# A change to a kernel

A Trainium2 kernel in Tile. Each change is traced through the code before it is run; then its result is given, and at the end why.

## The inputs

From the reference program:

~~~python
D_MODEL = 1024
BATCH = 1
SEQ = 256
DEPTH = 2
N_MIXERS = 2
N_POOL_LAYERS = (DEPTH + 1) // 2
N_ATTN_LAYERS = DEPTH // 2
ALPHA = (2.0 * DEPTH) ** 0.25
BETA = (8.0 * DEPTH) ** -0.25
LN_EPS = 1e-5
POOL_WINDOWS = (2, 4, 8, 16)
N_GROUPS = len(POOL_WINDOWS)
GROUP_W = D_MODEL // N_GROUPS
HEAD_DIM = 64
N_HEADS = D_MODEL // (2 * HEAD_DIM)
V_DIM = 2 * HEAD_DIM
D_ATTN = N_HEADS * V_DIM
Q_BLOCK = 128
NUM_BUCKETS = 32
MAX_EXACT = NUM_BUCKETS // 2
MAX_DISTANCE = 128
D_FF = ((int(math.ceil(8 * D_MODEL / 3)) + 255) // 256) * 256
DEPTH_2 = 1
N_HEADS_A = 8
N_HEADS_B = 8
D_A = N_HEADS_A * HEAD_DIM
D_B = N_HEADS_B * HEAD_DIM
N_IDX_HEADS = 8
IDX_DIM = 64
D_RNN = 512
N_RNN_BLOCKS = 8
RNN_BLOCK = D_RNN // N_RNN_BLOCKS
CONV_WIDTH = 4
LRU_C = 8.0
D_FF_2 = 4 * D_MODEL
MOBA_BLOCK = 256
MOBA_TOPK = 3
DSA_MAX_TOPK = 256
N_BUCKETS = 32
N_BRANCHES = 3
N_ATTN_HEADS = N_HEADS_A + N_HEADS_B
EPS = 1e-6
NEG = -1e30
D_IN = sum(IN_SPLITS)
_drawn_inputs = setup_inputs
def setup_inputs(seed=0):
    out = dict(first_inputs(seed))
    for name, value in second_inputs(seed + 1).items():
        if name != "x":
            out[name + "_2"] = value
    return out
def setup_inputs(seed=0):
    import zlib
    import numpy as np
    out = dict(_drawn_inputs(seed))
    spreads = {}
    factors = {'pool_scale': 4.373, 'subln_g': 5.042, 'b_r_2': 8.0, 'b_i_2': 6.576}
    for name, (base, spread) in spreads.items():
        noise = np.random.default_rng([zlib.crc32(name.encode()), seed]).standard_normal(out[name].shape)
        drawn = base * np.exp(spread * noise) if base else spread * noise
        out[name] = __import__('jax').numpy.asarray(drawn.astype(out[name].dtype))
    for name, factor in factors.items():
        out[name] = (out[name] * factor).astype(out[name].dtype)
    return out
~~~

## The kernel

This version passes the check below. Parts that the changes do not touch are left out, as marked.

~~~python
import math
from contextlib import ExitStack
import numpy as np
import concourse.bass as bass
import concourse.tile as tile
from concourse import mybir
from concourse.masks import make_identity
from concourse._compat import with_exitstack
F32 = mybir.dt.float32
F32R = mybir.dt.float32r
AF = mybir.ActivationFunctionType
ALU = mybir.AluOpType
PSUM = bass.MemoryType.PSUM
P = 128
D = 1024
T = 256
KT = D // P
D_FF = 2816
D_FF_2 = 4096
ALPHA = 4.0 ** 0.25
LN_EPS = 1e-5
EPS = 1e-6
LAMBDA_INIT = 0.8 - 0.6 * math.exp(-0.3)
NEG = -1e30
MARK = -3e38
IDX_SCALE = (8 ** -0.5) * (64 ** -0.5)
GELU_C = math.sqrt(2.0 / math.pi)
WINDOWS = (2, 4, 8, 16)
NREL = 383
W_BUFS = 4
RAW_BUFS = 5
QA, KA, VA, QB, KB, VB, QI, KI, XC, YC, GT = 0, 512, 1024, 1536, 2048, 2560, 3072, 3584, 3656, 4168, 4680
class Stream:
    def __init__(self, nc, pool, units):
        self.nc, self.pool, self.units = nc, pool, units
        self.raw, self.w, self.done = {}, {}, set()
        self.n_dma = self.n_split = self.n_used = 0
    def advance(self, n_dma=None, n_split=None):
        n_dma = 2 * len(self.units) if n_dma is None else n_dma
        n_split = len(self.units) if n_split is None else n_split
        while True:
            if self.n_dma < n_dma and self.n_dma < 2 * self.n_split + RAW_BUFS:
                i = self.n_dma
                src, (n, f) = self.units[i // 2]
                raw = self.pool.tile([P, n // 2, f], F32, tag="raw", name=f"raw{i}", bufs=RAW_BUFS)
# ... lines 46 to 50 left out
            if i < min(self.n_dma // 2, n_split) and (i < W_BUFS or self._free(i)):
                n, f = self.units[i][1]
                wh = self.pool.tile([P, n, f], F32R, tag="wh", name=f"wh{i}", bufs=W_BUFS)
                wl = self.pool.tile([P, n, f], F32R, tag="wl", name=f"wl{i}", bufs=W_BUFS)
                for h in range(2):
                    c = slice(h * (n // 2), (h + 1) * (n // 2))
                    raw = self.raw.pop(2 * i + h)
                    self.nc.scalar.copy(wh[:, c], raw)
                    self.nc.vector.tensor_sub(wl[:, c], raw, wh[:, c].bitcast(F32))
                self.w[i] = (wh, wl)
# ... lines 61 to 63 left out
    def _free(self, i):
        return len(self.done) > i - W_BUFS
    def take(self, n=1):
        out = []
        for _ in range(n):
            i = self.n_used
            assert i in self.w, f"unit {i} not loaded"
            out.append((i,) + self.w[i])
            self.n_used += 1
        return out
    def release(self, *us):
        for u in us:
            self.done.add(u[0])
        self.advance()
class Side:
    def __init__(self):
        self.active = []
    def add(self, gen, delay=0, after=(), first=False):
        self.active.insert(0 if first else len(self.active), [delay, gen, after])
        return gen
    def running(self, gens):
        return any(g in gens for _, g, _ in self.active)
    def tick(self):
        for e in list(self.active):
            if self.running(e[2]):
                continue
            if e[0]:
                e[0] -= 1
            elif next(e[1], self) is self:
                self.active.remove(e)
    def drain(self, *gens):
        while self.active if not gens else self.running(gens):
            self.tick()
@with_exitstack
def model_kernel(ctx: ExitStack, tc: tile.TileContext, a: dict, out: bass.AP, stop=None):
    nc = tc.nc
    sb = ctx.enter_context(tc.tile_pool(name="sb", bufs=1))
    ps = ctx.enter_context(tc.tile_pool(name="ps", bufs=1, space=PSUM))
    dr = ctx.enter_context(tc.tile_pool(name="dr", bufs=1, space=bass.MemoryType.DRAM))
    ctx.enter_context(tc.manual_schedule())
    uid = [0]
    BANKS = {"acc": 4, "mm": 2, "tr": 2}
    BUFS = {"rn": 6, "at": 8, "qk": 6, "gt": 4, "hh": 7, "hl": 7, "sm": 24, "bc": 4}
    def nm(s):
        uid[0] += 1
        return f"{s}_{uid[0]}"
    def bank(tag):
        return ps.tile([P, 512], F32, tag=tag, name=nm(tag), bufs=BANKS[tag])
    def gen(tag="rn", shape=(512,), dt=F32):
        return sb.tile([P] + list(shape), dt, tag=tag, name=nm(tag), bufs=BUFS[tag])
    def small(n):
        return gen("sm", (n,))
    def flat(t_):
        return t_.rearrange("p a b -> p (a b)")
    def pair(b):
        return b.rearrange("p (j c) -> p j c", j=2)
    side = Side()
    xs = [sb.tile([P, D], F32, name=f"x{t}") for t in range(2)]
    x2 = a["x"][0]
    band = [gen("qk", (4, P)) for _ in range(2)]
    tail = gen("qk", (4, 16))[0:16]
    x_tail = [gen("qk")[0:16] for _ in range(2)]
    load = nc.sync.dma_start
    load(xs[0][:, 0:512], x2[0:P, 0:512])
    load(band[0], a["c_band"][:, :, 0:P])
    load(xs[0][:, 512:D], x2[0:P, 512:D])
    def bcast(src, n=D):
        t_ = gen("bc", (n,))
        load(t_, bass.AP(src.tensor, src.offset, [[0, P], [1, n]]))
        return t_
    units = []
    def u_cols(w, c0, n=256):
        units.append((w.rearrange("(k p) f -> p k f", p=P)[:, :, c0:c0 + n], [w.shape[0] // P, n]))
    def u_rows(w, r0):
        units.append((w[r0:r0 + 256].rearrange("(k p) f -> p k f", p=P), [2, D]))
    def u_ffn(mats, down, n_a):
        nch = down.shape[0] // 256
        for c in range(nch):
            for m in mats:
                u_cols(m, c * 256)
            if c == n_a:
                for j in range(n_a):
                    u_rows(down, j * 256)
            elif c > n_a:
                u_rows(down, (c - 1) * 256)
        u_rows(down, (nch - 1) * 256)
# ... lines 150 to 154 left out
        u_cols(a["w_qkv"][0], 1024 + j * 256)
    u_cols(a["w_qkv"][0], 2048 + 768)
    for j in range(4):
        u_rows(a["w_o"][0], j * 256)
    u_ffn([a["w_gate"][1], a["w_up"][1]], a["w_down"][1], 2)
    w_in = a["w_in_2"][0]
    for c0 in (VA, VA + 256, VB, VB + 256):
        u_cols(w_in, c0)
    u_cols(w_in, KI, 72)
    for c0 in (QI, QI + 256, QA, KA, QA + 256, KA + 256, XC, YC, XC + 256, YC + 256, QB, KB, QB + 256, KB + 256):
        u_cols(w_in, c0)
    branches = (a["w_pa_2"][0], a["w_pb_2"][0], a["w_pc_2"][0])
    def u_gate(i, j):
        u_cols(w_in, GT + i * D + j * 256)
    def u_branch(i, j):
        u_cols(branches[i], j * 256)
    for i in (0, 2):
        for j in range(2):
            u_gate(i, j)
            u_branch(i, j)
    u_gate(1, 0)
    u_gate(1, 1)
    for j in range(4):
        if j > 1:
            for i in (0, 2):
                u_gate(i, j)
                u_branch(i, j)
            u_gate(1, j)
        u_branch(1, j)
        if j:
            u_rows(a["w_o_2"][0], (j - 1) * 256)
    u_rows(a["w_o_2"][0], 3 * 256)
    u_ffn([a["w_up_2"][0]], a["w_down_2"][0], 4)
    st = Stream(nc, sb, units)
    pw_raw = [sb.tile([P, 4, 256], F32, tag="raw", name=f"pw{h}", bufs=RAW_BUFS) for h in range(2)]
    pscale = bcast(a["pool_scale"][0])
# ... lines 191 to 194 left out
    load(tail, a["c_band"][112:P, :, P:144])
    for h in range(2):
        load(x_tail[h], x2[112:P, h * 512:(h + 1) * 512])
    ln_gb = bcast(a["ln_mix_g"][0]), bcast(a["ln_mix_b"][0])
    st.advance(3, 0)
    ident = sb.tile([P, P], F32, name="ident")
    make_identity(nc, ident)
    mhalf = sb.tile([P, 1], F32, name="mhalf")
    nc.gpsimd.memset(mhalf, -0.5)
    XTh = sb.tile([P, KT, T], F32R, name="XTh")
    XTl = sb.tile([P, KT, T], F32R, name="XTl")
    def split_from(src, h, l, scale=None):
        if scale is None:
            nc.scalar.copy(h, src)
            nc.vector.tensor_sub(l, src, h.bitcast(F32))
        else:
            nc.scalar.activation(h, src, AF.Copy if isinstance(scale, float) else AF.Identity, scale=scale)
            nc.vector.scalar_tensor_tensor(l, src, scale, h.bitcast(F32), op0=ALU.mult, op1=ALU.subtract)
    def mm3(o, lh, ll, rh, rl, first, last):
        nc.tensor.matmul(o, lhsT=lh, rhs=rh, start=first, stop=False)
        nc.tensor.matmul(o, lhsT=lh, rhs=rl, start=False, stop=False)
        nc.tensor.matmul(o, lhsT=ll, rhs=rh, start=False, stop=last)
    def proj_a(o, t, u):
        _, wh, wl = u
        s = slice(t * P, (t + 1) * P)
        for k in range(KT):
            mm3(o, XTh[:, k, s], XTl[:, k, s], wh[:, k], wl[:, k], k == 0, k == KT - 1)
    def proj_b(u, xT=None, n=256):
        _, wh, wl = u
        b = bank("mm")
        o = pair(b)
        nk = wh.shape[1]
        for j in range((n + P - 1) // P):
            m = min(P, n - j * P)
            c = slice(j * P, j * P + m)
            for k in range(nk):
                x_h, x_l = (XTh[:, k], XTl[:, k]) if xT is None else (xT[k // 2][0][:, k % 2], xT[k // 2][1][:, k % 2])
                mm3(o[:m, j], wh[:, k, c], wl[:, k, c], x_h, x_l, k == 0, k == nk - 1)
            if xT is None or j:
                side.tick()
        return b
    def down(acc, t, parts, first, last, halves=(0, 1)):
        s = slice(t * P, (t + 1) * P)
        for h in halves:
            c = slice(h * 512, (h + 1) * 512)
            for i, ((hh, hl), (_, wh, wl)) in enumerate(parts):
                for k in range(2):
                    mm3(acc[t][h], hh[:, k, s], hl[:, k, s], wh[:, k, c], wl[:, k, c],
                        first and i == 0 and k == 0, last and i == len(parts) - 1 and k == 1)
        if len(halves) == 2:
            side.tick()
    def accs():
        return [[bank("acc") for _ in range(2)] for _ in range(2)]
    def hidden():
        return gen("hh", (2, 256), F32R), gen("hl", (2, 256), F32R)
    def rsqrt(v, eps=None):
        n = v.shape[-1]
        if eps is not None:
            r = small(n)
            nc.vector.tensor_scalar_add(r, v, eps)
            v = r
        r2 = small(n)
        nc.gpsimd.tensor_tensor(r2, v, mhalf.to_broadcast([P, n]) if n > 1 else mhalf, ALU.pow)
        return r2
    HALF = (slice(0, 512), slice(512, 1024))
    def x_transposed(src, t, h):
        b = bank("tr")
        for k in range(4):
            nc.tensor.transpose(b[:, k * P:(k + 1) * P], src[:, k * P:(k + 1) * P], ident)
        s = slice(t * P, (t + 1) * P)
        split_from(b.rearrange("p (k c) -> p k c", k=4), XTh[:, 4 * h:4 * h + 4, s], XTl[:, 4 * h:4 * h + 4, s])
    def residual(t, acc, alpha, sums=None, squares=None):
        x = xs[t]
        for h, c in enumerate(HALF):
            if alpha is None:
                nc.vector.tensor_add(x[:, c], x[:, c], acc[h])
            else:
                nc.vector.scalar_tensor_tensor(x[:, c], x[:, c], alpha, acc[h], op0=ALU.mult, op1=ALU.add,
                                               accum_out=sums[:, h:h + 1])
            if squares is not None:
                square(x[:, c], squares[:, h:h + 1])
    def square(x, acc_col, bias=0.0):
        nc.scalar.activation(gen(), x, AF.Square, bias=bias, scale=1.0 / 32.0, accum_out=acc_col)
    def ln(t, acc, g, b):
# ... lines 279 to 293 left out
    def rms_apply(t, ss, g):
        v = small(1)
        nc.vector.tensor_scalar(v, ss[:, 0:1], ss[:, 1:2], EPS, op0=ALU.add, op1=ALU.add)
        rstd = rsqrt(v)
        y = [gen(), gen()]
        for h, c in enumerate(HALF):
            nc.vector.scalar_tensor_tensor(y[h], xs[t][:, c], rstd, g[:, c], op0=ALU.mult, op1=ALU.mult)
        return y
    def end_ln(t, acc, gb):
        ln(t, acc[t], *gb)
        yield
        for h, c in enumerate(HALF):
            x_transposed(xs[t][:, c], t, h)
    def end_ln_rms(t, acc, gb, g):
        ss = small(2)
        ln(t, acc[t], *gb)
        for h, c in enumerate(HALF):
            square(xs[t][:, c], ss[:, h:h + 1])
        y = rms_apply(t, ss, g)
        yield
        for h in range(2):
            x_transposed(y[h], t, h)
    def end_rms(t, acc, g):
        ss = small(2)
        residual(t, acc[t], None, squares=ss)
        y = rms_apply(t, ss, g)
        yield
        for h in range(2):
            x_transposed(y[h], t, h)
    def end_out(t, acc, g):
        ss = small(2)
        residual(t, acc[t], None, squares=ss)
        y = rms_apply(t, ss, g)
        for h, c in enumerate(HALF):
            nc.sync.dma_start(out[0][t * P:(t + 1) * P, c], y[h])
        yield
# ... lines 330 to 352 left out
        def transposed(mid, cs, t):
            tb = bank("tr")
            for i in range(2 * len(cs)):
                nc.tensor.transpose(tb[:, i * P:(i + 1) * P], mid[:, i * P:(i + 1) * P], ident)
            s = slice(t * P, (t + 1) * P)
            for i, c in enumerate(cs):
                split_from(tb[:, i * 256:(i + 1) * 256].rearrange("p (k c) -> p k c", k=2),
                           hT[c][0][:, :, s], hT[c][1][:, :, s])
# ... lines 361 to 403 left out
        def post_a(b):
            s, m = gen(shape=(256,)), gen(shape=(256,))
            nc.scalar.activation(s, b[:, 0:256], AF.Silu)
            nc.vector.tensor_mul(m, s, b[:, 256:512])
            return m
        def gate_b(b):
            s = gen()
            nc.scalar.activation(s, b, AF.Silu)
            return s
        def post_b(s, b):
            nc.vector.tensor_mul(s, s, b)
            return s
        return ffn(2, D_FF // 256, 2, post_a, gate_b, post_b, end, pending, aside=aside)
    R0 = dr.tile([24, NREL], F32, name="R0")
    Rd = dr.tile([24, P, NREL], F32, name="Rd")
    Rd_ap = Rd[:]
    nlam = sb.tile([P, 1], F32, name="nlam")
    sg = sb.tile([P, 1], F32, name="sg")
# ... lines 422 to 424 left out
    def load_small():
        load(tbl[0:32, 0:8], a["rel_table"])
        load(tbl[0:32, 8:24], a["rel_bias_2"])
        nc.gpsimd.memset(tbl[32:33, :], NEG)
        load(oh, a["c_onehot"])
        lp = a["lam_p"][0]
        load(lamb, bass.AP(lp.tensor, lp.offset, [[0, P], [1, 256]]))
        load(sg, a["subln_g"].rearrange("a v -> v a"))
    def position_bias():
        rb = bank("tr")
        nc.tensor.matmul(rb[:24, :NREL], lhsT=tbl, rhs=oh, start=True, stop=True)
        R = gen("gt", (NREL,))[:24]
# ... lines 437 to 447 left out
    def spread_bias(h0):
        load(Rd[h0:h0 + 4], R0[h0:h0 + 4][:, None, :].to_broadcast([4, P, NREL]))
    def load_bias(h0):
        bt = sb.tile([P, 4, T], F32, tag="bias", name=nm("bias"), bufs=2)
        load(bt, bass.AP(Rd_ap.tensor, Rd_ap.offset + h0 * P * NREL + 127, [[NREL - 1, P], [P * NREL, 4], [1, T]]))
        return bt
    pw = sb.tile([P, 8, 256], F32R, tag="wh", name="pw", bufs=W_BUFS).bitcast(F32)
# ... lines 455 to 478 left out
    def end_pool(t, pb):
        ln(t, pb, *ln_gb)
        yield
        for h, c in enumerate(HALF):
            x_transposed(xs[t][:, c], t, h)
# ... lines 484 to 492 left out
    def dump():
        next(pending, None)
        for t in range(2):
            nc.sync.dma_start(out[0][t * P:(t + 1) * P], xs[t])
# ... lines 497 to 499 left out
    def load_ln(g, b):
        gb1.append((bcast(g), bcast(b)))
    pending = swiglu(lambda t, acc: end_ln(t, acc, gb1[-1]), pending, {
        2: load_small, 3: lambda: load_ln(a["ln_ffn_g"][0], a["ln_ffn_b"][0]), 4: position_bias,
        5: lambda: spread_bias(0), 6: lambda: spread_bias(4)})
    if stop == "ffn0":
        return dump()
    def v_proj(v, n, pending):
        us = st.take(n)
        for t in range(2):
            if t:
                next(pending, None)
            for j0 in range(0, n, 2):
                b = bank("mm")
                js = range(j0, min(j0 + 2, n))
                for j in js:
                    proj_a(b[:, (j - j0) * 256:(j - j0 + 1) * 256], t, us[j])
                    if t:
                        st.release(us[j])
                nc.scalar.copy(v[t][:, j0 * 256:js[-1] * 256 + 256], b[:, 0:256 * len(js)])
    def v_last(v):
        u = st.take()[0]
        b = bank("mm")
        for t in range(2):
            proj_a(b[:, t * 256:(t + 1) * 256], t, u)
            if t:
                for i in range(2):
                    nc.scalar.copy(v[i][:, 768:1024], b[:, i * 256:(i + 1) * 256])
            side.tick()
        st.release(u)
    def proj_t():
        u = st.take()[0]
        b = proj_b(u)
        o = gen("qk", (2, 256))
        nc.scalar.copy(flat(o), b)
        st.release(u)
        return o
    SPAN = (slice(0, P), slice(P, 3 * P))
    def softmax_start(qT, kT, j, bias_of):
        bs = [bank("acc") for _ in range(2)]
        for t in range(2):
            for c in range(2):
                r = slice(c * 64, (c + 1) * 64)
                nc.tensor.matmul(bs[c][:, SPAN[t]], lhsT=qT[r, j, t * P:(t + 1) * P], rhs=kT[r, j, 0:P * (t + 1)],
                                 start=True, stop=True)
        nmx, sm = small(4), small(4)
        s = [gen("at", (384,)), gen("at", (384,))]
        for t in range(2):
            for c in range(2):
                i = 2 * t + c
                nc.vector.tensor_tensor_reduce(s[c][:, SPAN[t]], bs[c][:, SPAN[t]], bias_of(c, t), scale=-0.125,
                                               scalar=3e38, op0=ALU.add, op1=ALU.min, accum_out=nmx[:, i:i + 1])
            for c in range(2):
                i = 2 * t + c
                nc.scalar.activation(s[c][:, SPAN[t]], s[c][:, SPAN[t]], AF.Exp, bias=nmx[:, i:i + 1], scale=-1.0,
                                     accum_out=sm[:, i:i + 1])
        return s, sm
    def transpose3(src):
        tb = bank("tr")
        for k in range(3):
            nc.tensor.transpose(tb[:, k * P:(k + 1) * P], src[:, k * P:(k + 1) * P], ident)
        o = gen("at", (384,))
        nc.scalar.copy(o, tb[:, 0:384])
        return o
    def diff_head(qT, kT, j, head, hT, v, bias):
        (p0, p1), sm = softmax_start(qT, kT, j, lambda c, t: bias[head // 4][:, head % 4, P - t * P:T])
        yield
        rc, nr = small(4), small(2)
        nc.vector.reciprocal(rc, sm)
        nc.vector.tensor_scalar_mul(nr, rc.rearrange("p (t c) -> p c t", c=2)[:, 1], nlam)
        for t in range(2):
            nc.vector.tensor_scalar_mul(p0[:, SPAN[t]], p0[:, SPAN[t]], rc[:, 2 * t:2 * t + 1])
            nc.vector.scalar_tensor_tensor(p0[:, SPAN[t]], p1[:, SPAN[t]], nr[:, t:t + 1], p0[:, SPAN[t]],
                                           op0=ALU.mult, op1=ALU.add)
        yield
        aT = transpose3(p0)
        yield
        ob = bank("acc")
        vc = slice(head * P, (head + 1) * P)
        nc.tensor.matmul(ob[:, 0:P], lhsT=aT[:, 0:P], rhs=v[0][:, vc], start=True, stop=True)
        nc.tensor.matmul(ob[:, P:2 * P], lhsT=aT[:, P:2 * P], rhs=v[0][:, vc], start=True, stop=False)
        nc.tensor.matmul(ob[:, P:2 * P], lhsT=aT[:, 2 * P:3 * P], rhs=v[1][:, vc], start=False, stop=True)
        ss, ms = small(2), small(2)
        o = gen("at", (256,))
        for t in range(2):
            nc.scalar.activation(o[:, t * P:(t + 1) * P], ob[:, t * P:(t + 1) * P], AF.Square, accum_out=ss[:, t:t + 1])
        yield
        nc.vector.tensor_scalar(ms, ss, 1.0 / 128.0, LN_EPS, op0=ALU.mult, op1=ALU.add)
        rstd = rsqrt(ms)
        for t in range(2):
            c = slice(t * P, (t + 1) * P)
            nc.vector.tensor_scalar_mul(o[:, c], ob[:, c], rstd[:, t:t + 1])
        yield
        tb = bank("tr")
        for t in range(2):
            c = slice(t * P, (t + 1) * P)
            nc.tensor.transpose(tb[:, c], o[:, c], ident)
        split_from(tb[:, 0:256], hT[0][:, j], hT[1][:, j], sg)
    bias = [load_bias(0), load_bias(4)]
    v = [gen("bc", (D,)) for _ in range(2)]
    v_proj(v, 3, pending)
    hts = []
    heads = []
    for j in range(4):
        qT, kT = proj_t(), proj_t()
        hts.append(hidden())
        for i in range(2):
            heads.append(side.add(diff_head(qT, kT, i, 2 * j + i, hts[j], v, bias), 2 * i if j < 3 else i))
    v_last(v)
    gb = bcast(a["ln_mix_g"][1]), bcast(a["ln_mix_b"][1])
    parts = list(zip(hts, st.take(4)))
    acc = [[bank("mm"), bank("mm")], None]
    for j in range(2):
        down(acc, 0, parts[j:j + 1], j == 0, False)
    side.drain(*heads[:6])
    down(acc, 0, parts[2:3], False, False)
    side.drain()
    acc[1] = [bank("acc"), bank("acc")]
    down(acc, 1, parts[:1], True, False)
    st.release(parts[0][1])
    pending = finish_layer(acc, lambda t, acc: end_ln(t, acc, gb), parts[3:], parts[1:])
    if stop == "attn":
        return dump()
    cw = sb.tile([P, 4, 4], F32, name="cw")
    par = sb.tile([P, 4, 4], F32, name="par")
    nbri = sb.tile([P, 2, 4], F32, name="nbri")
    sp8 = sb.tile([P, 3, 4], F32, name="sp8")
    def load_rnn():
        def vec4(w):
            return w.rearrange("(c p) -> p c", p=P)
        for i in range(4):
            load(cw[:, i], vec4(a["conv_w_2"][0, i]))
        for i, n_ in enumerate(("conv_b_2", "b_r_2", "b_i_2", "lru_lambda_2")):
            load(par[:, i], vec4(a[n_][0]))
    def rnn_params():
        nc.vector.tensor_scalar_mul(nbri, par[:, 1:3], -1.0)
        lam = par[:, 3]
        nl, ab, e, z, z2, ser = (small(4) for _ in range(6))
        nc.vector.tensor_scalar_mul(nl, lam, -1.0)
        nc.vector.tensor_tensor(ab, lam, nl, ALU.min)
        nc.scalar.activation(e, ab, AF.Exp)
        nc.vector.tensor_scalar_add(z, e, 2.0)
        nc.vector.reciprocal(z, z)
        nc.vector.tensor_mul(z, z, e)
        nc.vector.tensor_mul(z2, z, z)
        nc.vector.tensor_scalar(ser, z2, 1.0 / 17.0, 1.0 / 15.0, op0=ALU.mult, op1=ALU.add)
        for d in (13, 11, 9, 7, 5, 3, 1):
            nc.vector.tensor_mul(ser, ser, z2)
            nc.vector.tensor_scalar_add(ser, ser, 1.0 / d)
        nc.vector.tensor_mul(ser, ser, z)
        nc.vector.tensor_scalar(nl, nl, 0.0, None, op0=ALU.max)
        nc.vector.scalar_tensor_tensor(sp8[:, 0], ser, 2.0, nl, op0=ALU.mult, op1=ALU.add)
        nc.vector.tensor_scalar_mul(sp8[:, 1], sp8[:, 0], -8.0)
        nc.vector.tensor_scalar_mul(sp8[:, 2], sp8[:, 0], -16.0)
        nc.vector.tensor_scalar_mul(sp8[:, 0], sp8[:, 0], 8.0)
    rg = []
    pending = swiglu(lambda t, acc: end_ln_rms(t, acc, gb1[-1], rg[0]), pending, {
        2: load_rnn, 3: lambda: load_ln(a["ln_ffn_g"][1], a["ln_ffn_b"][1]),
        4: lambda: rg.append(bcast(a["norm_mix_g_2"][0])), 5: lambda: spread_bias(8), 6: lambda: spread_bias(12),
        7: lambda: spread_bias(16), 8: lambda: spread_bias(20), 9: rnn_params})
    if stop == "ffn1":
        return dump()
    bias_a = [load_bias(8), load_bias(12)]
    v = [gen("bc", (D,)) for _ in range(2)]
    v_proj(v, 4, pending)
    wri = gen("bc", (2, 4, P))
    nc.gpsimd.memset(wri, 0.0)
    for i, n_ in enumerate(("w_r_2", "w_i_2")):
        w = a[n_][0].rearrange("(c two) p d -> two p c d", two=2)
        for q in range(2):
            load(wri[q * 64:(q + 1) * 64, i, :, q * 64:(q + 1) * 64], w[q])
    u = st.take()[0]
    kb_ = proj_b(u, n=72)
    kwT = gen("at", (T,))
    kiT = gen("at", (T,))
    nc.scalar.copy(kwT[:72], kb_[:72, 0:T])
    nc.scalar.copy(kiT[0:64], kb_[:64, 0:T])
    load(kiT[64:128], kwT[0:64])
    st.release(u)
    qiT = [proj_t(), proj_t()]
    wi = sb.tile([P, 2, 8], F32, name="wi")
    wks = [sb.tile([P, P * (t + 1)], F32, name=f"wk{t}") for t in range(2)]
    def indexer():
        tb = bank("tr")
        for t in range(2):
            nc.tensor.transpose(tb[:, t * P:t * P + 72], kwT[:72, t * P:(t + 1) * P], ident[:72, :72])
        for t in range(2):
            nc.vector.tensor_copy(wi[:, t], tb[:, t * P + 64:t * P + 72])
        yield
        for t in range(2):
            nk = P * (t + 1)
            sc = gen("at", (T,))[:, 0:nk]
            for hp in range(4):
                sv = [bank("acc")[:, 0:nk] for _ in range(2)]
                rl = [gen("at", (T,))[:, 0:nk] for _ in range(2)]
                qv = qiT[hp // 2]
                for c in range(2):
                    r = slice(c * 64, (c + 1) * 64)
                    nc.tensor.matmul(sv[c], lhsT=qv[r, hp % 2, t * P:(t + 1) * P], rhs=kiT[r, 0:nk],
                                     start=True, stop=True)
                for c in range(2):
                    nc.scalar.activation(rl[c], sv[c], AF.Relu)
                    w = wi[:, t, 2 * hp + c:2 * hp + c + 1]
                    if hp == 0 and c == 0:
                        nc.vector.tensor_scalar_mul(sc, rl[c], w)
                    else:
                        nc.vector.scalar_tensor_tensor(sc, rl[c], w, sc, op0=ALU.mult, op1=ALU.add)
                if hp % 2:
                    yield
            nc.vector.tensor_scalar_mul(sc, sc, IDX_SCALE)
            nc.gpsimd.affine_select(wks[t], sc, pattern=[[-1, nk]], compare_op=ALU.is_ge, fill=NEG, base=t * P,
                                    channel_multiplier=1)
    bias0 = []
    bias_b = {}
    def select_keys():
        for t in range(2):
            wk = wks[t]
            for r in range(8):
                m8 = small(8)
                nc.vector.max(m8, wk)
                nc.vector.match_replace(wk, m8, wk, MARK)
                if r % 4 == 3 or (t and r % 2):
                    yield
            nc.vector.tensor_scalar(wk, wk, MARK, 8.0 * NEG, op0=ALU.not_equal, op1=ALU.mult)
    def mask_bias(j):
        bias_b[j] = load_bias(16 + 4 * j)
        if not j:
            bias0.append(gen("bc", (8, P)))
        yield
        yield
        nc.vector.tensor_tensor(bias0[0][:, 4 * j:4 * j + 4], bias_b[j][:, :, P:T],
                                wks[0][:, None, :].to_broadcast([P, 4, P]), ALU.add)
        yield
        nc.vector.tensor_tensor(bias_b[j], bias_b[j], wks[1][:, None, :].to_broadcast([P, 4, T]), ALU.add)
    ycT = [hidden(), hidden()]
    def recurrent(j, xr, y):
        xc, rg_, ig, tt, av = (gen(shape=(2, T)) for _ in range(5))
        for i in range(2):
            c = 2 * j + i
            xp = xr[:, i]
            nc.vector.tensor_scalar(xc[:, i], xp, cw[:, 3, c:c + 1], par[:, 0, c:c + 1], op0=ALU.mult, op1=ALU.add)
            for w in range(1, 4):
                nc.vector.scalar_tensor_tensor(xc[:, i, w:], xp[:, :T - w], cw[:, 3 - w, c:c + 1], xc[:, i, w:],
                                               op0=ALU.mult, op1=ALU.add)
            yield
        gbk = [bank("tr"), bank("tr")]
        for gi, dst in enumerate((rg_, ig)):
            for i in range(2):
                c = 2 * j + i
                nc.tensor.matmul(gbk[gi][:, i * T:(i + 1) * T], lhsT=wri[:, gi, c], rhs=xc[:, i], start=True, stop=True)
                nc.scalar.activation(dst[:, i], gbk[gi][:, i * T:(i + 1) * T], AF.Exp, bias=nbri[:, gi, c:c + 1],
                                     scale=-1.0)
        yield
        for dst in (rg_, ig):
            nc.vector.tensor_scalar(dst, dst, 1.0, 1e18, op0=ALU.add, op1=ALU.min)
        nc.vector.tensor_mul(tt, rg_, ig)
        nc.vector.reciprocal(tt[:, 0], tt[:, 0])
        yield
        nc.vector.reciprocal(tt[:, 1], tt[:, 1])
        nc.vector.tensor_mul(av, tt, rg_)
        yield
        nc.vector.tensor_mul(rg_, tt, ig)
        nc.vector.tensor_mul(ig, av, xc)
        for i in range(2):
            c = 2 * j + i
            nc.scalar.activation(tt[:, i], rg_[:, i], AF.Tanh, scale=sp8[:, 0, c:c + 1])
            nc.scalar.activation(av[:, i], rg_[:, i], AF.Exp, scale=sp8[:, 1, c:c + 1])
            nc.scalar.activation(xc[:, i], rg_[:, i], AF.Exp, scale=sp8[:, 2, c:c + 1])
        yield
        nc.vector.scalar_tensor_tensor(tt, xc, 1.0, tt, op0=ALU.add, op1=ALU.mult)
        nc.vector.tensor_scalar_max(tt, tt, 1e-30)
        nc.scalar.activation(tt, tt, AF.Sqrt)
        y2 = xc
        nc.vector.tensor_mul(y2, y, y)
        yield
        nc.vector.tensor_mul(ig, ig, tt)
        hs = rg_
        for i in range(2):
            nc.vector.tensor_tensor_scan(hs[:, i], av[:, i], ig[:, i], 0.0, ALU.mult, ALU.add)
        yield
        nc.vector.tensor_scalar(y2, y2, 0.044715, 1.0, op0=ALU.mult, op1=ALU.add)
        nc.vector.tensor_mul(y2, y2, y)
        nc.scalar.activation(y2, y2, AF.Tanh, scale=GELU_C)
        yield
        nc.vector.scalar_tensor_tensor(y, y2, 1.0, y, op0=ALU.add, op1=ALU.mult)
        nc.vector.tensor_mul(y, y, hs)
        split_from(y, *ycT[j], 0.5)
    def head_pair(qT, kT, j, pr, b0, b1, v0, yT):
        p, sm = softmax_start(qT, kT, j, lambda c, t: (b0, b1)[t](2 * pr + c))
        yield
        rc = small(4)
        nc.vector.reciprocal(rc, sm)
        for t in range(2):
            for c in range(2):
                nc.vector.tensor_scalar_mul(p[c][:, SPAN[t]], p[c][:, SPAN[t]], rc[:, 2 * t + c:2 * t + c + 1])
        yield
        yield
        pT = [transpose3(p[c]) for c in range(2)]
        yield
        yield
        ob = bank("acc")
        for k in range(2):
            for c in range(2):
                r = slice(c * 64, (c + 1) * 64)
                vc = slice(v0 + (2 * pr + c) * 64, v0 + (2 * pr + c + 1) * 64)
                q = slice(k * P, T)
                nc.tensor.matmul(ob[r, q], lhsT=v[k][:, vc], rhs=pT[c][:, (0, T)[k]:(T, 384)[k]],
                                 start=k == 0, stop=k == 1, skip_group_check=True)
        split_from(ob[:, 0:T], yT[0][:, pr % 2], yT[1][:, pr % 2])
    yaT = [hidden(), hidden()]
    ybT = []
    ind = side.add(indexer())
    ma, d = [], []
    def heads_of(pairs, j, qT, kT, b0, b1, v0, yT, after=()):
        for i in range(2):
            g = head_pair(qT, kT, i, 2 * j + i, b0, b1, v0, yT)
            pairs.append(side.add(g, 0 if j else 3 * i, pairs[i:i + 1] if j else after, True))
    def moba(j):
        heads_of(ma, j, proj_t(), proj_t(), lambda h: bias_a[j][:, h % 4, P:T], lambda h: bias_a[j][:, h % 4], 0, yaT[j])
    def dsa(j, after):
        heads_of(d, j, proj_t(), proj_t(), lambda h: bias0[0][:, h], lambda h: bias_b[j][:, h % 4], 512, ybT[j], after)
    moba(0)
    sel = side.add(select_keys(), after=[ind])
    moba(1)
    xr, y = proj_t(), proj_t()
    rec = side.add(recurrent(0, xr, y), after=[sel])
    xr, y = proj_t(), proj_t()
    side.add(recurrent(1, xr, y), after=[rec])
    masks = [side.add(mask_bias(j), after=[sel] + ma[2 * j:2 * j + 2], first=True) for j in range(2)]
    ybT.extend((hidden(), hidden()))
    dsa(0, masks[:1])
    dsa(1, ())
    def gate():
        u = st.take()[0]
        b = proj_b(u)
        g = gen("gt")
        nc.scalar.activation(g, b, AF.Tanh, scale=0.5)
        st.release(u)
        return g
    def branch(g, yT):
        u = st.take()[0]
        b = proj_b(u, yT)
        nc.vector.scalar_tensor_tensor(g, g, 1.0, b, op0=ALU.add, op1=ALU.mult)
        st.release(u)
    m = []
    for j in range(2):
        g = gate()
        branch(g, yaT)
        m.append(g)
    for j in range(2):
        g = gate()
        branch(g, ycT)
        nc.vector.tensor_add(m[j], m[j], g)
    gbs = [gate(), gate()]
    side.drain()
    rg2 = bcast(a["norm_mlp_g_2"][0])
    acc = None
    prev = None
    late = []
    for j in range(4):
        if j < 2:
            mj, g = m[j], gbs[j]
        else:
            mj = gate()
            branch(mj, yaT)
            g = gate()
            branch(g, ycT)
            nc.vector.tensor_add(mj, mj, g)
            g = gate()
        branch(g, ybT)
        nc.vector.tensor_add(mj, mj, g)
        if acc is None:
            acc = accs()
        if j:
            u = st.take()[0]
            down(acc, 0, [(prev, u)], j == 1, False)
            if j == 3:
                late.append((prev, u))
            else:
                down(acc, 1, [(prev, u)], j == 1, False)
                st.release(u)
        prev = hidden()
        split_from(mj, flat(prev[0]), flat(prev[1]), 0.5)
    late.append((prev, st.take()[0]))
    pending = finish_layer(acc, lambda t, acc: end_rms(t, acc, rg2), late[-1:], late)
    if stop == "mix":
        return dump()
    rg3 = []
    def post(b):
        s = gen()
        nc.scalar.activation(s, b, AF.Relu)
        nc.vector.tensor_mul(s, s, b)
        return s
    ffn(1, D_FF_2 // 256, 4, post, post, None, lambda t, acc: end_out(t, acc, rg3[0]), pending,
        aside={5: lambda: rg3.append(bcast(a["final_norm_g_2"]))})
_INS = ['x', 'pool_w', 'pool_scale', 'w_qkv', 'w_o', 'lam_p', 'subln_g', 'rel_table', 'w_gate', 'w_up', 'w_down',
        'ln_mix_g', 'ln_mix_b', 'ln_ffn_g', 'ln_ffn_b', 'rel_bias_2', 'norm_mix_g_2', 'w_in_2', 'conv_w_2',
# ... lines 897 to 900 left out
    tt = np.arange(T)
    for g, win in enumerate(WINDOWS):
        cnt = np.minimum(tt + 1, win)
        src, dst = tt[:, None], tt[None, :]
# ... lines 905 to 918 left out
def build(inputs, stop=None):
    import concourse.bacc as _bacc
    nc = _bacc.Bacc("TRN2", target_bir_lowering=False, num_devices=1)
    arrays, args = {}, {}
    for name, v in [(n, inputs[n]) for n in _INS] + list(_constants().items()):
        v = np.ascontiguousarray(v)
        arrays[f"in_{name}_dram"] = v
        args[name] = nc.dram_tensor(f"in_{name}_dram", v.shape, mybir.dt.from_np(v.dtype), kind="ExternalInput").ap()
    out = nc.dram_tensor("out_0_dram", (1, T, D), F32, kind="ExternalOutput").ap()
    with tile.TileContext(nc) as tc:
        model_kernel(tc, args, out, stop)
    return nc, arrays
def kernel(**inputs):
    from concourse.bass_utils import run_bass_kernel_spmd as _run
    nc, arrays = build(inputs)
    r = _run(nc, [arrays], core_ids=[0])
    return r.results[0]["out_0_dram"]
~~~

## The check

Each version is built for the chip and then run in the instruction-level simulator with its race detector on. The run must end, and the outputs must be finite and agree with the reference within bounds. A version can fail by a data race, a semaphore race, a deadlock, NaN or inf, wrong values, a read of memory that it has not written, or a refusal by the build. The simulator fills memory that was never written with NaN and refuses most reads of bytes that still belong to an earlier tile. Tile gives a tile its slot at its first write; tiles of one tag take their slots in the order in which the code first writes them, while other ready work may be reordered; a deadlock over slots is found when the kernel is built.

## Change 1, to the kernel above

~~~diff
--- before.py
+++ after.py
@@ -103,7 +103,7 @@
     ctx.enter_context(tc.manual_schedule())
     uid = [0]
     BANKS = {"acc": 4, "mm": 2, "tr": 2}
-    BUFS = {"rn": 6, "at": 8, "qk": 6, "gt": 4, "hh": 7, "hl": 7, "sm": 24, "bc": 4}
+    BUFS = {"rn": 8, "at": 6, "qk": 6, "gt": 4, "hh": 7, "hl": 7, "sm": 14, "bc": 4}
     def nm(s):
         uid[0] += 1
         return f"{s}_{uid[0]}"
@@ -161,19 +161,19 @@
     for c0 in (VA, VA + 256, VB, VB + 256):
         u_cols(w_in, c0)
     u_cols(w_in, KI, 72)
-    for c0 in (QI, QI + 256, QA, KA, QA + 256, KA + 256, XC, YC, XC + 256, YC + 256, QB, KB, QB + 256, KB + 256):
+    for c0 in (QI, QI + 256, QA, KA, QA + 256, KA + 256, XC, XC + 256, YC, YC + 256, QB, KB, QB + 256, KB + 256):
         u_cols(w_in, c0)
     branches = (a["w_pa_2"][0], a["w_pb_2"][0], a["w_pc_2"][0])
     def u_gate(i, j):
         u_cols(w_in, GT + i * D + j * 256)
     def u_branch(i, j):
         u_cols(branches[i], j * 256)
+    u_gate(1, 0)
+    u_gate(1, 1)
     for i in (0, 2):
         for j in range(2):
             u_gate(i, j)
             u_branch(i, j)
-    u_gate(1, 0)
-    u_gate(1, 1)
     for j in range(4):
         if j > 1:
             for i in (0, 2):
@@ -201,6 +201,10 @@
     make_identity(nc, ident)
     mhalf = sb.tile([P, 1], F32, name="mhalf")
     nc.gpsimd.memset(mhalf, -0.5)
+    one = sb.tile([P, 1], F32, name="one")
+    nc.gpsimd.memset(one, 1.0)
+    tiny = sb.tile([P, 1], F32, name="tiny")
+    nc.gpsimd.memset(tiny, 1e-30)
     XTh = sb.tile([P, KT, T], F32R, name="XTh")
     XTl = sb.tile([P, KT, T], F32R, name="XTl")
     def split_from(src, h, l, scale=None):
@@ -535,7 +539,7 @@
         st.release(u)
         return o
     SPAN = (slice(0, P), slice(P, 3 * P))
-    def softmax_start(qT, kT, j, bias_of):
+    def softmax(qT, kT, j, bias_of, out):
         bs = [bank("acc") for _ in range(2)]
         for t in range(2):
             for c in range(2):
@@ -549,11 +553,14 @@
                 i = 2 * t + c
                 nc.vector.tensor_tensor_reduce(s[c][:, SPAN[t]], bs[c][:, SPAN[t]], bias_of(c, t), scale=-0.125,
                                                scalar=3e38, op0=ALU.add, op1=ALU.min, accum_out=nmx[:, i:i + 1])
+        yield
+        for t in range(2):
             for c in range(2):
                 i = 2 * t + c
                 nc.scalar.activation(s[c][:, SPAN[t]], s[c][:, SPAN[t]], AF.Exp, bias=nmx[:, i:i + 1], scale=-1.0,
                                      accum_out=sm[:, i:i + 1])
-        return s, sm
+        out.extend((s, sm))
+        yield
     def transpose3(src):
         tb = bank("tr")
         for k in range(3):
@@ -562,8 +569,9 @@
         nc.scalar.copy(o, tb[:, 0:384])
         return o
     def diff_head(qT, kT, j, head, hT, v, bias):
-        (p0, p1), sm = softmax_start(qT, kT, j, lambda c, t: bias[head // 4][:, head % 4, P - t * P:T])
-        yield
+        sx = []
+        yield from softmax(qT, kT, j, lambda c, t: bias[head // 4][:, head % 4, P - t * P:T], sx)
+        (p0, p1), sm = sx
         rc, nr = small(4), small(2)
         nc.vector.reciprocal(rc, sm)
         nc.vector.tensor_scalar_mul(nr, rc.rearrange("p (t c) -> p c t", c=2)[:, 1], nlam)
@@ -622,7 +630,6 @@
         return dump()
     cw = sb.tile([P, 4, 4], F32, name="cw")
     par = sb.tile([P, 4, 4], F32, name="par")
-    nbri = sb.tile([P, 2, 4], F32, name="nbri")
     sp8 = sb.tile([P, 3, 4], F32, name="sp8")
     def load_rnn():
         def vec4(w):
@@ -632,7 +639,6 @@
         for i, n_ in enumerate(("conv_b_2", "b_r_2", "b_i_2", "lru_lambda_2")):
             load(par[:, i], vec4(a[n_][0]))
     def rnn_params():
-        nc.vector.tensor_scalar_mul(nbri, par[:, 1:3], -1.0)
         lam = par[:, 3]
         nl, ab, e, z, z2, ser = (small(4) for _ in range(6))
         nc.vector.tensor_scalar_mul(nl, lam, -1.0)
@@ -718,7 +724,7 @@
                 m8 = small(8)
                 nc.vector.max(m8, wk)
                 nc.vector.match_replace(wk, m8, wk, MARK)
-                if r % 4 == 3 or (t and r % 2):
+                if t or r % 2:
                     yield
             nc.vector.tensor_scalar(wk, wk, MARK, 8.0 * NEG, op0=ALU.not_equal, op1=ALU.mult)
     def mask_bias(j):
@@ -732,70 +738,81 @@
         yield
         nc.vector.tensor_tensor(bias_b[j], bias_b[j], wks[1][:, None, :].to_broadcast([P, 4, T]), ALU.add)
     ycT = [hidden(), hidden()]
-    def recurrent(j, xr, y):
-        xc, rg_, ig, tt, av = (gen(shape=(2, T)) for _ in range(5))
-        for i in range(2):
-            c = 2 * j + i
-            xp = xr[:, i]
-            nc.vector.tensor_scalar(xc[:, i], xp, cw[:, 3, c:c + 1], par[:, 0, c:c + 1], op0=ALU.mult, op1=ALU.add)
-            for w in range(1, 4):
-                nc.vector.scalar_tensor_tensor(xc[:, i, w:], xp[:, :T - w], cw[:, 3 - w, c:c + 1], xc[:, i, w:],
-                                               op0=ALU.mult, op1=ALU.add)
-            yield
-        gbk = [bank("tr"), bank("tr")]
-        for gi, dst in enumerate((rg_, ig)):
+    def recurrent(xr, y):
+        xc, r, u, (tt0, a0) = ([gen(shape=(2, T)) for _ in range(2)] for _ in range(4))
+        for j in range(2):
             for i in range(2):
                 c = 2 * j + i
-                nc.tensor.matmul(gbk[gi][:, i * T:(i + 1) * T], lhsT=wri[:, gi, c], rhs=xc[:, i], start=True, stop=True)
-                nc.scalar.activation(dst[:, i], gbk[gi][:, i * T:(i + 1) * T], AF.Exp, bias=nbri[:, gi, c:c + 1],
-                                     scale=-1.0)
-        yield
-        for dst in (rg_, ig):
-            nc.vector.tensor_scalar(dst, dst, 1.0, 1e18, op0=ALU.add, op1=ALU.min)
-        nc.vector.tensor_mul(tt, rg_, ig)
-        nc.vector.reciprocal(tt[:, 0], tt[:, 0])
-        yield
-        nc.vector.reciprocal(tt[:, 1], tt[:, 1])
-        nc.vector.tensor_mul(av, tt, rg_)
-        yield
-        nc.vector.tensor_mul(rg_, tt, ig)
-        nc.vector.tensor_mul(ig, av, xc)
-        for i in range(2):
-            c = 2 * j + i
-            nc.scalar.activation(tt[:, i], rg_[:, i], AF.Tanh, scale=sp8[:, 0, c:c + 1])
-            nc.scalar.activation(av[:, i], rg_[:, i], AF.Exp, scale=sp8[:, 1, c:c + 1])
-            nc.scalar.activation(xc[:, i], rg_[:, i], AF.Exp, scale=sp8[:, 2, c:c + 1])
-        yield
-        nc.vector.scalar_tensor_tensor(tt, xc, 1.0, tt, op0=ALU.add, op1=ALU.mult)
-        nc.vector.tensor_scalar_max(tt, tt, 1e-30)
-        nc.scalar.activation(tt, tt, AF.Sqrt)
-        y2 = xc
-        nc.vector.tensor_mul(y2, y, y)
-        yield
-        nc.vector.tensor_mul(ig, ig, tt)
-        hs = rg_
-        for i in range(2):
-            nc.vector.tensor_tensor_scan(hs[:, i], av[:, i], ig[:, i], 0.0, ALU.mult, ALU.add)
-        yield
-        nc.vector.tensor_scalar(y2, y2, 0.044715, 1.0, op0=ALU.mult, op1=ALU.add)
-        nc.vector.tensor_mul(y2, y2, y)
-        nc.scalar.activation(y2, y2, AF.Tanh, scale=GELU_C)
-        yield
-        nc.vector.scalar_tensor_tensor(y, y2, 1.0, y, op0=ALU.add, op1=ALU.mult)
-        nc.vector.tensor_mul(y, y, hs)
-        split_from(y, *ycT[j], 0.5)
+                nc.scalar.activation(xc[j][:, i], xr[j][:, i], AF.Identity, bias=par[:, 0, c:c + 1],
+                                     scale=cw[:, 3, c:c + 1])
+        yield
+        for j in range(2):
+            for i in range(2):
+                c = 2 * j + i
+                for w in range(1, 4):
+                    nc.vector.scalar_tensor_tensor(xc[j][:, i, w:], xr[j][:, i, :T - w], cw[:, 3 - w, c:c + 1],
+                                                   xc[j][:, i, w:], op0=ALU.mult, op1=ALU.add)
+                yield
+        yield
+        for j in range(2):
+            for gi, dst in enumerate((r[j], u[j])):
+                b = bank("tr")
+                for i in range(2):
+                    c = 2 * j + i
+                    nc.tensor.matmul(b[:, i * T:(i + 1) * T], lhsT=wri[:, gi, c], rhs=xc[j][:, i], start=True,
+                                     stop=True)
+                    nc.scalar.activation(dst[:, i], b[:, i * T:(i + 1) * T], AF.Sigmoid, bias=par[:, 1 + gi, c:c + 1])
+                yield
+        for j in range(2):
+            nc.vector.tensor_mul(u[j], u[j], xc[j])
+        av = [a0, r[0]]
+        th, e2 = [tt0, xc[0]], xc
+        for j in range(2):
+            for i in range(2):
+                c = 2 * j + i
+                z = r[j][:, i]
+                nc.scalar.activation(e2[j][:, i], z, AF.Exp, scale=sp8[:, 2, c:c + 1])
+                nc.scalar.activation(th[j][:, i], z, AF.Tanh, scale=sp8[:, 0, c:c + 1])
+                nc.scalar.activation(av[j][:, i], z, AF.Exp, scale=sp8[:, 1, c:c + 1])
+                yield
+            nc.vector.scalar_tensor_tensor(th[j], e2[j], 1.0, th[j], op0=ALU.add, op1=ALU.mult)
+        y2 = [xc[1], r[1]]
+        for j in range(2):
+            nc.scalar.activation(y2[j], y[j], AF.Square)
+            nc.scalar.activation(y2[j], y2[j], AF.Identity, scale=0.044715, bias=one)
+        yield
+        for j in range(2):
+            nc.vector.tensor_mul(y2[j], y2[j], y[j])
+        for j in range(2):
+            nc.scalar.activation(th[j], th[j], AF.Sqrt, bias=tiny)
+        yield
+        for j in range(2):
+            nc.vector.tensor_mul(u[j], u[j], th[j])
+            nc.scalar.activation(y2[j], y2[j], AF.Tanh, scale=GELU_C)
+        for j in range(2):
+            for i in range(2):
+                nc.vector.tensor_tensor_scan(th[j][:, i], av[j][:, i], u[j][:, i], 0.0, ALU.mult, ALU.add)
+        yield
+        for j in range(2):
+            nc.vector.scalar_tensor_tensor(y[j], y2[j], 1.0, y[j], op0=ALU.add, op1=ALU.mult)
+            nc.vector.tensor_mul(y[j], y[j], th[j])
+        yield
+        for j in range(2):
+            nc.scalar.activation(ycT[j][0], y[j], AF.Copy, scale=0.5)
+        yield
+        for j in range(2):
+            nc.vector.scalar_tensor_tensor(ycT[j][1], y[j], 0.5, ycT[j][0].bitcast(F32), op0=ALU.mult, op1=ALU.subtract)
     def head_pair(qT, kT, j, pr, b0, b1, v0, yT):
-        p, sm = softmax_start(qT, kT, j, lambda c, t: (b0, b1)[t](2 * pr + c))
-        yield
+        sx = []
+        yield from softmax(qT, kT, j, lambda c, t: (b0, b1)[t](2 * pr + c), sx)
+        p, sm = sx
         rc = small(4)
         nc.vector.reciprocal(rc, sm)
         for t in range(2):
             for c in range(2):
                 nc.vector.tensor_scalar_mul(p[c][:, SPAN[t]], p[c][:, SPAN[t]], rc[:, 2 * t + c:2 * t + c + 1])
         yield
-        yield
         pT = [transpose3(p[c]) for c in range(2)]
-        yield
         yield
         ob = bank("acc")
         for k in range(2):
@@ -805,7 +822,10 @@
                 q = slice(k * P, T)
                 nc.tensor.matmul(ob[r, q], lhsT=v[k][:, vc], rhs=pT[c][:, (0, T)[k]:(T, 384)[k]],
                                  start=k == 0, stop=k == 1, skip_group_check=True)
-        split_from(ob[:, 0:T], yT[0][:, pr % 2], yT[1][:, pr % 2])
+        h, l = yT[0][:, pr % 2], yT[1][:, pr % 2]
+        nc.scalar.copy(h, ob[:, 0:T])
+        yield
+        nc.vector.tensor_sub(l, ob[:, 0:T], h.bitcast(F32))
     yaT = [hidden(), hidden()]
     ybT = []
     ind = side.add(indexer())
@@ -813,7 +833,7 @@
     def heads_of(pairs, j, qT, kT, b0, b1, v0, yT, after=()):
         for i in range(2):
             g = head_pair(qT, kT, i, 2 * j + i, b0, b1, v0, yT)
-            pairs.append(side.add(g, 0 if j else 3 * i, pairs[i:i + 1] if j else after, True))
+            pairs.append(side.add(g, 2 if j else 4 * i, pairs[i:i + 1] if j else after, True))
     def moba(j):
         heads_of(ma, j, proj_t(), proj_t(), lambda h: bias_a[j][:, h % 4, P:T], lambda h: bias_a[j][:, h % 4], 0, yaT[j])
     def dsa(j, after):
@@ -821,10 +841,9 @@
     moba(0)
     sel = side.add(select_keys(), after=[ind])
     moba(1)
-    xr, y = proj_t(), proj_t()
-    rec = side.add(recurrent(0, xr, y), after=[sel])
-    xr, y = proj_t(), proj_t()
-    side.add(recurrent(1, xr, y), after=[rec])
+    xr = proj_t(), proj_t()
+    y = proj_t(), proj_t()
+    side.add(recurrent(xr, y))
     masks = [side.add(mask_bias(j), after=[sel] + ma[2 * j:2 * j + 2], first=True) for j in range(2)]
     ybT.extend((hidden(), hidden()))
     dsa(0, masks[:1])
@@ -842,6 +861,7 @@
         nc.vector.scalar_tensor_tensor(g, g, 1.0, b, op0=ALU.add, op1=ALU.mult)
         st.release(u)
     m = []
+    gbs = [gate(), gate()]
     for j in range(2):
         g = gate()
         branch(g, yaT)
@@ -850,7 +870,6 @@
         g = gate()
         branch(g, ycT)
         nc.vector.tensor_add(m[j], m[j], g)
-    gbs = [gate(), gate()]
     side.drain()
     rg2 = bcast(a["norm_mlp_g_2"][0])
     acc = None
~~~

### Trace

1. The diff, in order.
 - BUFS: `rn` 6→8, `at` 8→6, `sm` 24→14; `gt` stays 4.
 - Units: XC, YC reordered to `XC, XC + 256, YC, YC + 256`; `u_gate(1, 0)` and `u_gate(1, 1)` move before the `(0, 2)` gates.
 - New [P,1] tiles `one` and `tiny`; `nbri` removed.
 - `softmax_start` becomes the generator `softmax`, with a yield before the Exp; `diff_head` and `head_pair` use it.
 - `select_keys` yields more often.
 - `recurrent` handles both halves with eight `rn` tiles, Sigmoid gates and one `tr` bank at a time.
 - `head_pair` defers `tensor_sub(l, ...)`; `heads_of` delays change.
 - `recurrent` is added once, without `after`.
 - `gbs = [gate(), gate()]` moves ahead of the `m` loops.

2. Space, printed tiles, bytes per partition: xs 8192, XT 16384, raw 20480, wh and wl 65536, bias 8192, rn 16384, at 6·1536 = 9216, qk 12288, gt 8192, hh and hl 28672, bc 16384, ident 512, wks 1536, sm 14·32 = 448, other small ones about 416. The sum is about 212832 against 208 KiB = 212992, the usable size that the Trainium skill's SBUF page gives approximately. Growth over the passing code is 4096 − 3072 − 320 − 32 + 64 = 736. The tiles `tbl`, `oh` and `lamb` are allocated in lines left out, so the total cannot be finished. No refusal follows from the printed lines.

3. Units against takes. New take order: xr takes XC and XC+256, y takes YC and YC+256; this matches the unit order. Then `gbs` takes gates (1,0) and (1,1), now first; then for i=0, j=0,1: gate, branch; then the same for i=2. This matches. The later loop (j=2: gates and branches 0 and 2, gate 1, branch 1, then w_o rows) is unchanged. No weight is swapped.

4. `at` with 6 slots, diff heads. Per head: n1 takes 2 (`s`), n3 drops p1, n4 takes aT and drops p0, n5 takes o and drops aT, n7 ends. Four ticks pass per j; starts fall at ticks 5, 7, 9, 11, 13, 15, 17, 18. A middle odd tick peaks at 4, an even tick at 5. At tick 18 the head begun at 17 holds 2, the one at 15 holds 1, the one at 13 holds 1, and the new head adds 2: 6. Every tile to be reused has its last reader earlier in the code. This holds.

5. `at` in the second phase. kiT, sc and rl×2 make 4. Ticks 1–4 run the indexer's first four steps inside `moba(0)`. At tick 5 head 0 takes 2, then the indexer takes rl×2 while holding kiT and sc: 6. At tick 6 sc goes. Head 1 (delay 4) starts at tick 9, when head 0 holds its two pT: 4. The later pairs (starts 13, 17) repeat that 4. It fits exactly.

6. `qk` with 6 slots. qi ends at tick 5, moba(0)'s pair at tick 9 and moba(1)'s at tick 17. At tick 16 the live ones are moba(1) 2, xr 2 and y 2. dsa(0) writes its first tile after tick 18. `recurrent` starts at tick 17; xr's last read is in its fifth step, tick 21, and dsa(1) writes after ticks 22 and 24. Enough slots remain.

7. `rn` in `recurrent`: 2·4 = 8 tiles, all from one call, with no other `rn` user until it ends. Reuse: `av[1]` is r[0], written by half 1's Exp after half 0's reads of r[0]. `th[1]` is xc[0], whose last read as e2[0] is the stt for j=0, earlier in the code. `y2[0]` is xc[1], read as e2[1] by the stt for j=1 before `AF.Square` writes it. `y2[1]` is r[1], last read by the z activations. The order closes.

8. The maths. Sigmoid with `par[:, 1 + gi]` gives r and the input gate directly, so dropping `nbri` leaves no reader. The scan gets a and u·xc·sqrt, as before. `bias=tiny` replaces the floor by an added 1e-30. `one` and `tiny` are written by memset near the start. The gelu factor is 1 + 0.044715·y², as before.

9. Masks. `mask_bias(0)` runs from tick 19, after select_keys ends at 18. `load_bias(16)` needs one of 2 bias slots; `bias_a[0]` had its last read in head 1's first step, tick 9. `mask_bias(1)` starts at tick 23, after `bias_a[1]`'s last read at 17; dsa(1)'s first head reads at about tick 31. `sm` stays below 14: nmx, sm, rc and one m8 per actor. PSUM `acc` sees two bs plus one ob, at most 3 live.

10. Moving `gbs` raises a question about `gt`, 4 slots. `gate()` holds `g = gen("gt")`, first written by `nc.scalar.activation(g, b, AF.Tanh, scale=0.5)`. Before the change: m[0], m[1] and one passing g make 3, with g dead after `tensor_add(m[j], m[j], g)`; then gbs adds 2, total 4. Now gbs[0] and gbs[1] come first (2), the loop over `yaT` appends m[0] and m[1] (4), and the loop over `ycT` opens with `g = gate()`: a fifth live tile.

11. Can one of the four be released before that write? m[0] is last read at `split_from(mj, ...)`, after `nc.vector.tensor_add(m[j], m[j], g)`, which reads the fifth tile. m[1] needs its own such add, which comes after the fifth tile's. gbs[0] is last read by `tensor_add(mj, mj, g)` with mj = m[0], after the fifth tile has been added into m[0]. gbs[1] comes one trip later, into m[1]. So every release depends, by data, on the tile that waits for a slot. Reordering of ready work does not help, since first writes of a tag follow code order.

12. Does some earlier `gt` tile alter the count? `position_bias` takes one in the first ffn, dead long before, and it could only take slots. `side` generators use no `gt`. The count of 5 against `"gt": 4` stands, whatever the inputs.

13. Weighing. The fits in steps 4 to 9 close on the printed lines; the tight space total is open but rests on left-out lines. The cycle over `gt` is certain on every schedule and is met while slots are assigned at build time, before any value is computed. The forecast is a deadlock found by the build, at the first `gate()` of the `ycT` loop.

Verdict before the run: it deadlocks (chance of passing: 3 in 100).

### Result

The version deadlocked.

~~~text
DeadlockException: Deadlock detected!
Tile raw227_7563 (needed by I-7564, InstDMACopy from kernel.py::46) is waiting for a slot of tag 'raw' of pool 'sb' (bufs=5); all of that tag's slots are held by raw222_7339, raw223_7421, raw224_7423, raw225_7473, raw226_7475.
Tile gt_675_7555 (needed by I-7556, InstActivation from kernel.py::855) is waiting for a slot of tag 'gt' of pool 'sb' (bufs=4); all of that tag's slots are held by gt_634_7088, gt_643_7182, gt_650_7268, gt_661_7413.
Tile mm_678_7610 (needed by I-7611, InstMatmult from kernel.py::218) is waiting for a slot of tag 'mm' of pool 'ps' (bufs=2); all of that tag's slots are held by mm_667_7477, mm_676_7567.
If the tiles on a line above must be live at the same time, raise bufs= for their tag or give some of them another tag.
  line 952, in kernel: nc, arrays = build(inputs)
  line 947, in build: with tile.TileContext(nc) as tc:
~~~

## Trying a fix

Steps 10 and 11 found this. In the message, `gt_675_7555` is the first `ycT` gate; its four holders `gt_634_7088`, `gt_643_7182`, `gt_650_7268` and `gt_661_7413` are `gbs` and `m`. The `raw` and `mm` waits queue behind it. The passing gate needs a slot outside `gt`.

~~~diff
--- before.py
+++ after.py
@@ -849,8 +849,8 @@
     dsa(0, masks[:1])
     dsa(1, ())
-    def gate():
+    def gate(tag="gt"):
         u = st.take()[0]
         b = proj_b(u)
-        g = gen("gt")
+        g = gen(tag)
         nc.scalar.activation(g, b, AF.Tanh, scale=0.5)
         st.release(u)
@@ -868,5 +868,5 @@
         m.append(g)
     for j in range(2):
-        g = gate()
+        g = gate("rn")
         branch(g, ycT)
         nc.vector.tensor_add(m[j], m[j], g)
~~~

`gt` then peaks at four and no memory is added. `recurrent` takes 20 steps; `dsa`, `gbs`, the `yaT` loop and the first `ycT` gate give 8 + 4 + 6 + 2 = 20 ticks, so its `rn` tiles are finished before the gate's write, and `ycT` is written before its branch. That margin is zero. The remaining risks are the tight space total of step 2 and a fault in the new `recurrent` that the deadlock hid. Chance of passing: 80 in 100.

The patched version passed the check.

The run confirms that the `gt` cycle was the one fault the check met and that `recurrent` ends in time; the patched version was not run on a chip. The zero margin applies to `ycT` alone: its last write is in step 20 of `recurrent`, on the last tick before the branch reads it. The last use of an `rn` tile is in step 18, `nc.vector.tensor_mul(y[j], y[j], th[j])`, two ticks before the gate's write. The patch cures the fault and keeps the change, but ties two gates to slots that `recurrent` frees. "needs a slot outside `gt`" is too narrow: `gbs` and its units could follow the `ycT` loop, with a drain before that loop's branches. This would take back the move of `gbs`.

## Why change 1 failed

The deciding rule, from the code and the message: a tag cannot have more tiles live than `bufs`, and a first write that waits for a slot can never get one when every holder's last read depends on that write. Before the change, `gbs` was written after the `ycT` loop, when each passing `g` was already dead, so four was the maximum.

On a chip. The build stops while the instructions are being ordered, so no program exists and nothing reaches a chip.

The trace in hindsight. The forecast was right. Steps 10 and 11 decided it, but the words "by data" in step 11 are too wide. They hold for m[0] and gbs[0]. The last reads of m[1] and gbs[1] follow the add of the second `ycT` gate, whose first write comes after the waiting one by the order of the tag. The patched version keeps the same BUFS and adds no tile, so the total that step 2 left open does fit. It also keeps the slot counts of `at`, `rn` and `sm` and the new `recurrent` arithmetic, which settles those doubts for the check. The trace did not foresee the `mm` and `raw` lines, which are likely consequences.

To carry over. When a change moves the point where long-held tiles of a tag are first written, recount the live tiles of that tag at each later first write against `bufs`, and check whether any holder can be released without the waiting tile.
